# A change to a kernel

A Trainium2 kernel in Tile. Each change is traced through the code before it is run; then its result is given, and at the end why.

## The inputs

From the reference program:

~~~python
D_MODEL = 2048
BATCH = 1
SEQ = 512
DEPTH = 2
N_MIXERS = 2
N_SSD_LAYERS = (DEPTH + 1) // 2
N_SB_LAYERS = DEPTH // 2
PLE_DIM = 256
SSD_EXPAND = 2
SSD_D_INNER = SSD_EXPAND * D_MODEL
SSD_HEAD_DIM = 64
SSD_N_HEADS = SSD_D_INNER // SSD_HEAD_DIM
SSD_N_GROUPS = 8
SSD_HEADS_PER_GROUP = SSD_N_HEADS // SSD_N_GROUPS
SSD_D_STATE = 128
SSD_D_CONV = 4
SSD_CHUNK = 128
SSD_CONV_DIM = SSD_D_INNER + 2 * SSD_N_GROUPS * SSD_D_STATE
SSD_IN_DIM = SSD_D_INNER + SSD_CONV_DIM + SSD_N_HEADS
SB_HEAD_DIM = 128
SB_N_HEADS = D_MODEL // SB_HEAD_DIM
SB_WIDTH = SB_N_HEADS * SB_HEAD_DIM
SB_QBLOCK = 128
NORM_EPS = 1e-6
GATED_NORM_EPS = 1e-5
kernel_name = "ssd_stickbreaking_interleaved_ple"
_drawn_inputs = setup_inputs
def setup_inputs(seed: int = 0) -> dict:
    key = jax.random.key(seed)
    ks = jax.random.split(key, 24)
    f32 = jnp.float32
    nrm = lambda k, shape, sc: jax.random.normal(k, shape, f32) * sc
    dt0 = jnp.exp(jax.random.uniform(ks[7], (N_SSD_LAYERS, SSD_N_HEADS), f32)
                  * (math.log(0.1) - math.log(0.001)) + math.log(0.001))
    return {
        "x": nrm(ks[0], (BATCH, SEQ, D_MODEL), 1.0),
        "p": nrm(ks[1], (DEPTH, BATCH, SEQ, PLE_DIM), 1.0),
        "norm_w": 1.0 + nrm(ks[2], (DEPTH, D_MODEL), 0.02),
        "ssd_in_w": nrm(ks[3], (N_SSD_LAYERS, D_MODEL, SSD_IN_DIM), D_MODEL ** -0.5),
        "ssd_conv_w": nrm(ks[4], (N_SSD_LAYERS, SSD_D_CONV, SSD_CONV_DIM), SSD_D_CONV ** -0.5),
        "ssd_conv_b": nrm(ks[5], (N_SSD_LAYERS, SSD_CONV_DIM), 0.02),
        "ssd_dt_bias": dt0 + jnp.log(-jnp.expm1(-dt0)),
        "ssd_a_log": jnp.log(jax.random.uniform(ks[8], (N_SSD_LAYERS, SSD_N_HEADS), f32, 1.0, 16.0)),
        "ssd_d": 1.0 + nrm(ks[9], (N_SSD_LAYERS, SSD_N_HEADS), 0.02),
        "ssd_gnorm_w": 1.0 + nrm(ks[10], (N_SSD_LAYERS, SSD_D_INNER), 0.02),
        "ssd_out_w": nrm(ks[11], (N_SSD_LAYERS, SSD_D_INNER, D_MODEL), SSD_D_INNER ** -0.5),
        "sb_in_w": nrm(ks[12], (N_SB_LAYERS, D_MODEL, 4 * SB_WIDTH), D_MODEL ** -0.5),
        "sb_qn_w": 1.0 + nrm(ks[13], (N_SB_LAYERS, SB_HEAD_DIM), 0.02),
        "sb_kn_w": 1.0 + nrm(ks[14], (N_SB_LAYERS, SB_HEAD_DIM), 0.02),
        "sb_out_w": nrm(ks[15], (N_SB_LAYERS, SB_WIDTH, D_MODEL), SB_WIDTH ** -0.5),
        "ple_norm_w": 1.0 + nrm(ks[16], (DEPTH, D_MODEL), 0.02),
        "ple_gate_w": nrm(ks[17], (DEPTH, D_MODEL, D_MODEL), D_MODEL ** -0.5),
        "ple_proj_w": nrm(ks[18], (DEPTH, PLE_DIM, D_MODEL), 0.5 * PLE_DIM ** -0.5),
    }
def setup_inputs(seed=0):
    import zlib
    import numpy as np
    out = dict(_drawn_inputs(seed))
    spreads = {}
    factors = {'ssd_conv_b': 2.789,
     'ssd_d': 5.352,
     'ssd_gnorm_w': 4.082,
     'sb_qn_w': 8.0,
     'sb_kn_w': 8.0,
     'ple_norm_w': 8.0}
    for name, (base, spread) in spreads.items():
        noise = np.random.default_rng([zlib.crc32(name.encode()), seed]).standard_normal(out[name].shape)
        drawn = base * np.exp(spread * noise) if base else spread * noise
        out[name] = __import__('jax').numpy.asarray(drawn.astype(out[name].dtype))
    for name, factor in factors.items():
        out[name] = (out[name] * factor).astype(out[name].dtype)
    return out
~~~

## The kernel

This version passes the check below. Parts that the changes do not touch are left out, as marked.

~~~python
from contextlib import ExitStack
import numpy as np
import concourse.bass as bass
import concourse.tile as tile
from concourse import mybir
from concourse._compat import with_exitstack
F32 = mybir.dt.float32
F32R = mybir.dt.float32r
AF = mybir.ActivationFunctionType
ALU = mybir.AluOpType
PSUM = bass.MemoryType.PSUM
DRAM = bass.MemoryType.DRAM
P = 128
T = 512
D = 2048
KT = D // P
NG = 8
HG = 8
NH = 64
NC = 4
AH = 16
EARLY = 5
EARLY_SB = 8
LN_SET = "natural_log_exp_and_others"
class Flow:
    def __init__(self, tc):
        self.tc, self.t, self.prev, self.jobs = tc, 0.0, None, []
    def _queue(self, ins, us):
        if self.prev is not None:
            self.tc.add_manual_dep(
                ins.ins,
                self.prev,
                mybir.DependencyInfo(mybir.DependencyClass.NoSync, mybir.DependencyReason.DATA),
                reason="order",
            )
        self.prev = ins.ins.name
        self.t += us
    def mm(self, out, lhsT, rhs, start=True, stop=True):
        n = int(np.prod(rhs.shape[1:]))
        rows = n if rhs.dtype == F32R else 4 * n
        self._queue(self.tc.nc.tensor.matmul(out, lhsT, rhs, start=start, stop=stop), rows / 2370.0)
    def transpose(self, out, src, ident):
        self._queue(self.tc.nc.tensor.transpose(out, src, ident), 0.22)
    def spawn(self, job):
        entry = [self.t, job]
        self.jobs.append(entry)
        self._run(entry)
    def _run(self, entry):
        while entry[0] <= self.t:
            try:
                entry[0] = self.t + next(entry[1])
            except StopIteration:
                self.jobs.remove(entry)
                return
    def poll(self):
        for entry in list(self.jobs):
            self._run(entry)
    def drain(self):
        while self.jobs:
            self.t = max(self.t, min(e[0] for e in self.jobs))
            self.poll()
@with_exitstack
def trunk(
    ctx: ExitStack, tc: tile.TileContext, xT, pT, vecs, hvecs, consts, w_dt, w_in, w_out, w_sb, w_v, w_sbo, w_gate, w_ple, out
):
    nc = tc.nc
    V, S, G = nc.vector, nc.scalar, nc.gpsimd
    fl = Flow(tc)
    cpool = ctx.enter_context(tc.tile_pool(name="cpool", bufs=1))
    act = ctx.enter_context(tc.tile_pool(name="act", bufs=1))
    wp = ctx.enter_context(tc.tile_pool(name="wp", bufs=3))
    rp = ctx.enter_context(tc.tile_pool(name="rp", bufs=1))
    mmp = ctx.enter_context(tc.tile_pool(name="mmp", bufs=4, space=PSUM))
    pxp = ctx.enter_context(tc.tile_pool(name="pxp", bufs=4, space=PSUM))
    dram = ctx.enter_context(tc.tile_pool(name="dram", bufs=1, space=DRAM))
    y_d = dram.tile([32 * P, T], F32, name="y_d")
    o_d = dram.tile([AH * P, T], F32, name="o_d")
    ac_d = dram.tile([NH, T], F32, name="ac_d")
    h_d = dram.tile([EARLY * P, T], F32, name="h_d")
    def px(name="px"):
        return pxp.tile([P, T], F32, tag="px", name=name)
    S.preload_act_table_set("exp_and_others")
    cst = cpool.tile([P, 4, P], F32, name="cst")
    vec = cpool.tile([P, 410], F32, name="vec")
    hv = cpool.tile([NH, 2], F32, name="hv")
    nc.sync.dma_start(vec, vecs)
    ident, tri, up, ones = cst[:, 0, :], cst[:, 1, :], cst[:, 2, :], cst[:, 3, :]
    cstr = cpool.tile([P, 4, P], F32R, name="cstr")
    up_r, low_r, r128, r512 = (cstr[:, i, :] for i in range(4))
    nw = [vec[:, 0:16], vec[:, 16:32]]
    plw = [vec[:, 32:48], vec[:, 48:64]]
    gnw = vec[:, 64:96]
    dsk = vec[:, 96:128]
# ... lines 94 to 96 left out
    eps6 = cpool.tile([P, 2], F32, name="eps6")
    V.memset(eps6[:, 0:1], 1e-6)
    V.memset(eps6[:, 1:2], 1e-5)
    onesd = cpool.tile([P, P], F32, name="onesd")
    V.memset(onesd, 1.0 / D)
    def block(src, offset=4000):
        with tc.high_priority(offset=offset):
            raw = wp.tile([P, 8, P], F32, tag="raw", name="raw", bufs=2)
            nc.sync.dma_start(raw, src)
            wh = wp.tile([P, 8, P], F32R, tag="wh", name="wh")
            S.copy(wh, raw)
            wl = wp.tile([P, 8, P], F32R, tag="wl", name="wl")
            V.tensor_tensor(wl, raw, wh.bitcast(F32), op=ALU.subtract)
        return wh, wl
    def split(dst_h, dst_l, src, scale=None):
        if scale is None:
            S.copy(dst_h, src)
            V.tensor_tensor(dst_l, src, dst_h.bitcast(F32), op=ALU.subtract)
        else:
            S.activation(dst_h, src, AF.Copy, scale=scale)
            V.scalar_tensor_tensor(dst_l, src, scale, dst_h.bitcast(F32), op0=ALU.mult, op1=ALU.subtract)
    def act_tiles(k):
        return (
            act.tile([P, T], F32R, tag=f"ah{k}", name=f"ah{k}"),
            act.tile([P, T], F32R, tag=f"al{k}", name=f"al{k}"),
        )
    def staged(pool, tags, src, k0, k1):
        acts = []
        for k in range(k0, k1):
            tag, bufs = tags[k % len(tags)]
            raw = pool.tile([P, T], F32, tag=tag, name="stg", bufs=bufs)
            nc.sync.dma_start(raw, src[k * P : (k + 1) * P, :])
            acts.append(act_tiles(k % KT))
            split(*acts[-1], raw)
        return acts
    def mm3(ps, wh, wl, xh, xl, start=True, stop=True):
        fl.mm(ps, wh, xh, start=start, stop=False)
        fl.mm(ps, wh, xl, start=False, stop=False)
        fl.mm(ps, wl, xh, start=False, stop=stop)
    def mm2(ps, w, xh, xl, start=True, stop=True):
        fl.mm(ps, w, xh, start=start, stop=False)
        fl.mm(ps, w, xl, start=False, stop=stop)
    def unit(src, acts):
        ps = mmp.tile([P, T], F32, tag="mm", name="mm")
        n = len(acts)
        for b in range(n // 8):
            wh, wl = block(src[:, 8 * b : 8 * b + 8, :])
            for k in range(8):
                kk = 8 * b + k
                mm3(ps, wh[:, k, :], wl[:, k, :], acts[kk][0], acts[kk][1], kk == 0, kk == n - 1)
                fl.poll()
        return ps
    def rsqrt(dst, ps, eps):
        a = rp.tile([P, T], F32, tag="rsa", name="rsa")
        S.activation(a, ps, AF.Ln, bias=eps)
        S.activation(dst, a, AF.Exp, scale=-0.5)
        V.tensor_tensor(a, dst, dst, op=ALU.mult)
        V.scalar_tensor_tensor(a, ps, eps, a, op0=ALU.add, op1=ALU.mult)
        V.tensor_scalar(a, a, -0.5, 1.5, op0=ALU.mult, op1=ALU.add)
        V.tensor_tensor(dst, dst, a, op=ALU.mult)
    def act_set(name):
        with tc.high_priority(offset=100000):
            tc.keep_in_program_order(S.preload_act_table_set(name))
    def silu(dst, half, tmp):
        S.activation(tmp, half, AF.Tanh)
        S.activation(tmp, tmp, AF.Identity, bias=1.0)
        G.tensor_tensor(dst, half, tmp, op=ALU.mult)
    def row_scale(rbc, ssq, delay):
        yield delay
        ps = px("px_n")
        fl.mm(ps, onesd, ssq)
        rsqrt(rbc, ps, eps6[:, 0:1])
    def start_row_scale(ssq, delay=5.0):
        rbc = rp.tile([P, T], F32, tag="rbc", name="rbc", bufs=2)
        fl.spawn(row_scale(rbc, ssq, delay))
        return rbc
    with ExitStack() as st:
        sp = st.enter_context(tc.tile_pool(name="sp", bufs=1))
        def tmp(name):
            return sp.tile([P, T], F32, tag="tmp", name=name, bufs=3)
        acts = []
        ssq = rp.tile([P, T], F32, tag="ssq", name="ssq")
        xs_ = []
        for k in range(KT):
            xk = sp.tile([P, T], F32, tag=f"xc{k % 4}", name="xk", bufs=2)
            nc.sync.dma_start(xk, xT[k * P : (k + 1) * P, :])
            xs_.append(xk)
            if k == 0:
                dwh, dwl = block(w_dt, 0)
            elif k == 1:
                bwh, bwl = block(w_in[0][:, 0:8, :], 0)
                nc.sync.dma_start(cst, consts)
                nc.sync.dma_start(hv, hvecs)
            elif k == 6:
                bw2 = block(w_in[0][:, 8:16, :], 0)
            ah, al = act_tiles(k)
            split(ah, al, xk, scale=nw[0][:, k : k + 1])
            acts.append((ah, al))
            if k == 0:
                S.activation(ssq, xk, AF.Square)
            else:
                sq = tmp("sq")
                S.activation(sq, xk, AF.Square)
                (G if k % 2 else V).tensor_tensor(ssq, ssq, sq, op=ALU.add)
        V.tensor_copy(up_r, up)
        V.tensor_copy(low_r, tri)
        V.tensor_scalar(r128, ones, 1.0 / 128.0, None, op0=ALU.mult)
        V.tensor_scalar(r512, ones, 1.0 / 512.0, None, op0=ALU.mult)
        psd = mmp.tile([P, T], F32, tag="mm", name="psd")
        psB = mmp.tile([P, T], F32, tag="mm", name="psB")
# ... lines 207 to 213 left out
        rbc = start_row_scale(ssq, 0.5)
        fl.drain()
        dtt = sp.tile([P, NC, NH], F32, name="dtt")
        adtt = sp.tile([P, NC, NH], F32, name="adtt")
        act_ = sp.tile([P, NC, NH], F32, name="act_")
        dte = sp.tile([P, NC, NH], F32, name="dte")
        cdb = sp.tile([P, NC, NH], F32, name="cdb")
        def dt_job():
            def d_(name, tag):
                return sp.tile([NH, T], F32, tag=tag, name=name)
# ... lines 224 to 238 left out
            na = sp.tile([NH, 1], F32, name="na")
# ... lines 240 to 265 left out
        for i in range(2):
            xr = sp.tile([P, T + 3], F32, name=f"xr{i}")
# ... lines 268 to 270 left out
        def conv(ps, u, dst):
            nonlocal n_conv
            xr = xrs[n_conv % 2]
            n_conv += 1
            V.tensor_tensor(xr[:, 3 : T + 3], ps, rbc, op=ALU.mult)
            cv = tmp("cv")
            S.activation(cv, xr[:, 3 : T + 3], AF.Identity, bias=cb[:, u : u + 1], scale=cw[:, u, 3:4])
            for tap in (2, 1, 0):
                V.scalar_tensor_tensor(cv, xr[:, tap : tap + T], cw[:, u, tap : tap + 1], cv, op0=ALU.mult, op1=ALU.add)
            silu(dst, cv, tmp("sg"))
        def scan(g, BT, CT, xc, zs):
# ... lines 282 to 284 left out
            for c in range(NC):
# ... lines 286 to 288 left out
                xd = sp.tile([P, HG, 64], F32, tag=f"xdt{c}", name=f"xdt{c}")
# ... lines 290 to 296 left out
                if c < NC - 1:
                    w_ = sp.tile([P, HG, 64], F32, tag="xw", name="xw")
                    G.tensor_tensor(w_, xd, dte[:, c, hs].unsqueeze(2).broadcast_to([P, HG, 64]), op=ALU.mult)
                    wh_ = sp.tile([P, T], F32R, tag="xwh", name="xwh")
                    wl_ = sp.tile([P, T], F32R, tag="xwl", name="xwl")
                    split(wh_, wl_, w_.rearrange("p h q -> p (h q)"))
                    xw.append((wh_, wl_))
                if c == 1:
# ... lines 305 to 308 left out
                    scT = sp.tile([P, NC, P], F32, tag="scT", name="scT")
# ... lines 310 to 315 left out
                    Bh = sp.tile([P, (NC - 1) * P], F32R, tag="Bh", name="Bh")
                    Bl = sp.tile([P, (NC - 1) * P], F32R, tag="Bl", name="Bl")
                    split(Bh, Bl, psb[:, : (NC - 1) * P])
                yield 4.0
                if c >= 1:
# ... lines 321 to 324 left out
                    sc = sp.tile([P, HG, 64], F32, tag=f"st{e}", name=f"st{e}")
# ... lines 326 to 333 left out
            sacc = sp.tile([P, T], F32, tag="sacc", name="sacc")
            ys = []
            for i in range(4):
                eA = sp.tile([P, T - P], F32, tag="eA", name="eA", bufs=2)
                Ms = []
                for hh in range(2):
                    h = g * HG + 2 * i + hh
                    ab = sp.tile([P, T], F32, tag="ab", name="ab", bufs=2)
                    nc.sync.dma_start(ab, ac_d[h : h + 1, :].broadcast_to([P, T]))
                    M = sp.tile([P, NC, P], F32, tag="Mt", name="M", bufs=4)
# ... lines 344 to 368 left out
                y = sp.tile([P, T], F32, tag="y", name="y", bufs=2)
                u = 4 * g + i
                V.scalar_tensor_tensor(y, xc[i], dsk[:, u : u + 1], psy, op0=ALU.mult, op1=ALU.add)
                G.tensor_tensor(y[:, P:], y[:, P:], eA, op=ALU.add)
                V.tensor_tensor(zs[i], y, zs[i], op=ALU.mult)
                ys.append(zs[i])
                if i == 0:
                    S.activation(sacc, ys[i], AF.Square)
                else:
                    sq = tmp("sq")
                    S.activation(sq, ys[i], AF.Square)
                    G.tensor_tensor(sacc, sacc, sq, op=ALU.add)
            yield 7.0
            psn = px("px_gn")
            sh = sp.tile([P, T], F32R, tag="Mt", name="sh", bufs=4)
            sl = sp.tile([P, T], F32R, tag="Mt", name="sl", bufs=4)
            split(sh, sl, sacc)
            yield 2.0
            mm2(psn, r512, sh, sl)
            rg = sp.tile([P, T], F32, tag="rg", name="rg")
            rsqrt(rg, psn, eps6[:, 1:2])
            for i in range(4):
                u = 4 * g + i
                V.scalar_tensor_tensor(ys[i], ys[i], gnw[:, u : u + 1], rg, op0=ALU.mult, op1=ALU.mult)
                nc.sync.dma_start(y_d[u * P : (u + 1) * P, :], ys[i])
        for g in range(NG):
            u0, c0 = 10 * g, 6 * g
            BT = sp.tile([P, T], F32, tag="BT", name="BT", bufs=2)
            CT = sp.tile([P, T], F32, tag="CT", name="CT", bufs=2)
            conv(psB if g == 0 else unit(w_in[u0], acts), c0, BT)
            if g == 0:
                fl.spawn(dt_job())
            conv(unit(w_in[u0 + 1], acts), c0 + 1, CT)
            xc = []
            for i in range(4):
                ps = unit(w_in[u0 + 2 + i], acts)
                xi = sp.tile([P, T], F32, tag=f"xc{i}", name=f"xc{i}", bufs=2)
                conv(ps, c0 + 2 + i, xi)
                xc.append(xi)
            zs = [None] * 4
            fl.spawn(scan(g, BT, CT, xc, zs))
            for i in range(4):
                ps = unit(w_in[u0 + 6 + i], acts)
                zi = sp.tile([P, T], F32, tag=f"zs{i}", name=f"zs{i}")
                V.scalar_tensor_tensor(zi, ps, 0.5, rbc, op0=ALU.mult, op1=ALU.mult)
                silu(zi, zi, tmp("sg"))
                zs[i] = zi
        acts = staged(sp, [(f"xc{i}", 2) for i in range(4)], y_d, 0, KT)
        for j in range(EARLY):
            ps = unit(w_out[j][:, :KT, :], acts)
            hx = sp.tile([P, T], F32, tag="BT", name="hx", bufs=2)
            nc.sync.dma_start(hx, xT[j * P : (j + 1) * P, :])
            V.tensor_tensor(hx, ps, hx, op=ALU.add)
            nc.sync.dma_start(h_d[j * P : (j + 1) * P, :], hx)
        fl.drain()
    lp = ctx.enter_context(tc.tile_pool(name="lp", bufs=1, reuse_waits="tile"))
    h = []
    def add_sq(lq, ssq, j):
        if j == 0:
            S.activation(ssq, h[j], AF.Square)
        else:
            sq = lq.tile([P, T], F32, tag="sq2", name="sq2", bufs=2)
            S.activation(sq, h[j], AF.Square)
            G.tensor_tensor(ssq, ssq, sq, op=ALU.add)
    def norm_acts(w):
        acts = []
        for k in range(KT):
            ah, al = act_tiles(k)
            split(ah, al, h[k], scale=w[:, k : k + 1])
            acts.append((ah, al))
        return acts
    def ple(lq, layer, ssq):
        acts = norm_acts(plw[layer])
        rbc = start_row_scale(ssq)
        pr = lq.tile([P, 2, T], F32, tag="pr", name="pr")
        nc.sync.dma_start(pr, pT[layer].rearrange("(k p) t -> p k t", p=P))
        ph = lq.tile([P, 2, T], F32R, tag="ph", name="ph")
        pl = lq.tile([P, 2, T], F32R, tag="pl", name="pl")
        split(ph, pl, pr)
        nssq = rp.tile([P, T], F32, tag="ssq", name="ssq")
        for j in range(KT):
            if j % 4 == 0:
                vh, vl = block(w_ple[layer, j // 4])
            psp = px("px_p")
            for k in range(2):
                kk = 2 * (j % 4) + k
                mm3(psp, vh[:, kk, :], vl[:, kk, :], ph[:, k, :], pl[:, k, :], k == 0, k == 1)
            ps = unit(w_gate[layer, j], acts)
            gt = lq.tile([P, T], F32, tag="gt", name="gt", bufs=2)
            V.tensor_tensor(gt, ps, rbc, op=ALU.mult)
            S.activation(gt, gt, AF.Sigmoid)
            V.tensor_tensor(gt, psp, gt, op=ALU.mult)
            V.tensor_tensor(h[j], h[j], gt, op=ALU.add)
            if layer == 0:
                add_sq(lq, nssq, j)
            else:
                nc.sync.dma_start(out[j * P : (j + 1) * P, :], h[j])
        return nssq
    with ExitStack() as st:
        lq = st.enter_context(tc.tile_pool(name="lq0", bufs=1, reuse_waits="tile"))
        for j in range(KT):
            h.append(lp.tile([P, T], F32, tag=f"h{j}", name=f"h{j}"))
            nc.sync.dma_start(h[j], (h_d if j < EARLY else xT)[j * P : (j + 1) * P, :])
        ssq = rp.tile([P, T], F32, tag="ssq", name="ssq")
        for j in range(EARLY, KT):
            ps = unit(w_out[j][:, :KT, :], acts)
            V.tensor_tensor(h[j], ps, h[j], op=ALU.add)
        acts = staged(lq, [("stg", 4)], y_d, KT, 2 * KT)
        for j in range(KT):
            ps = unit(w_out[j][:, KT:, :], acts)
            V.tensor_tensor(h[j], ps, h[j], op=ALU.add)
            add_sq(lq, ssq, j)
        ssq = ple(lq, 0, ssq)
    with ExitStack() as st:
        ap = st.enter_context(tc.tile_pool(name="ap", bufs=1, reuse_waits="tile"))
        acts = norm_acts(nw[1])
        act_set(LN_SET)
        rbc = start_row_scale(ssq, 12.0)
        qsc = ap.tile([P, 1], F32, name="qsc")
        V.tensor_scalar(qsc, qnw, 1.0 / float(np.sqrt(128.0)), None, op0=ALU.mult)
        rT = ap.tile([P, NC], F32, name="rT")
        def token_scale():
            yield 20.0
            pt = px("px_rt")
            for c in range(NC):
                fl.transpose(pt[:, c * P : (c + 1) * P], rbc[:, c * P : (c + 1) * P], ident)
            V.tensor_copy(rT, pt.rearrange("p (c l) -> p c l", l=P)[:, :, 0])
        fl.spawn(token_scale())
        def values(m):
            pv = [mmp.tile([P, T], F32, tag="mm", name="pv") for _ in range(NC)]
            ws = {}
            steps = [(k, c) for k in range(12) for c in range(NC)] + [(k, c) for c in range(NC) for k in range(12, KT)]
            vh = ap.tile([P, NC - 1, T], F32R, tag="vh", name="vh")
            vl = ap.tile([P, NC - 1, T], F32R, tag="vl", name="vl")
            v3 = ap.tile([P, T], F32, tag="v3", name="v3")
            for k, c in steps:
                if k // 2 not in ws:
                    wh, wl = block(w_v[m][:, k // 2, :].rearrange("p (a b) -> p a b", b=P))
                    ws[k // 2] = tuple(w.rearrange("p a b -> p (a b)").rearrange("p (k n) -> p k n", n=T) for w in (wh, wl))
                wh, wl = ws[k // 2]
                cs = slice(c * P, (c + 1) * P)
                xh, xl = acts[k][0][:, cs], acts[k][1][:, cs]
                fl.mm(pv[c], xh, wh[:, k % 2, :], start=k == 0, stop=False)
                fl.mm(pv[c], xl, wh[:, k % 2, :], start=False, stop=False)
                fl.mm(pv[c], xh, wl[:, k % 2, :], start=False, stop=k == KT - 1)
                fl.poll()
                if k == KT - 1:
                    if c < NC - 1:
                        split(vh[:, c, :], vl[:, c, :], pv[c], scale=rT[:, c : c + 1])
                    else:
                        V.tensor_scalar(v3, pv[c], rT[:, c : c + 1], None, op0=ALU.mult)
            return vh, vl, v3
        def normed(ps, w, tag, done):
            q = ap.tile([P, T], F32, tag="qs", name="qs", bufs=2)
            V.tensor_tensor(q, ps, rbc, op=ALU.mult)
            sq = ap.tile([P, T], F32, tag="e", name="sq3", bufs=2)
            S.activation(sq, q, AF.Square)
            sh = ap.tile([P, T], F32R, tag="sqh", name="sqh")
            sl = ap.tile([P, T], F32R, tag="sql", name="sql")
            split(sh, sl, sq)
            yield 5.0
            pn = px("px_qn")
            mm2(pn, r128, sh, sl)
            r = rp.tile([P, T], F32, tag="rsb", name="rq")
            rsqrt(r, pn, eps6[:, 0:1])
            V.scalar_tensor_tensor(q, q, w, r, op0=ALU.mult, op1=ALU.mult)
            qh = ap.tile([P, T], F32R, tag=tag + "h", name=tag + "h")
            ql = ap.tile([P, T], F32R, tag=tag + "l", name=tag + "l")
            split(qh, ql, q)
            done[tag] = (q, qh, ql)
        def attend(hd, done, vals):
# ... lines 540 to 547 left out
            def scores(i):
# ... lines 549 to 555 left out
                e = ap.tile([P, T], F32, tag="e", name="e", bufs=2)[:, :n]
# ... lines 557 to 559 left out
                lb = ap.tile([P, n], F32, tag=f"lb{i}", name=f"lb{i}")
                V.scalar_tensor_tensor(lb, pz, 0.0, e, op0=ALU.min, op1=ALU.subtract)
                lm = ap.tile([P, T], F32, tag="lm", name="lm", bufs=2)[:, :n]
# ... lines 563 to 568 left out
                if i < NC - 1:
                    V.tensor_tensor(lm[:, P:], lm[:, P:], A[i + 1][2], op=ALU.add)
                    ah = ap.tile([P, n], F32R, tag=f"lmh{i}", name=f"lmh{i}")
                    al = ap.tile([P, n], F32R, tag=f"lml{i}", name=f"lml{i}")
                    split(ah, al, lm)
                    A[i] = (ah, al, lm)
                else:
                    A[i] = (None, None, lm)
            def rest(i):
                n = T - i * P
                pr = px("px_r")[:, :n]
# ... lines 580 to 595 left out
            def split_att(i):
                n = T - i * P
                th = ap.tile([P, n], F32R, tag=f"lmh{i}", name=f"th{i}")
                tl = ap.tile([P, n], F32R, tag=f"lml{i}", name=f"tl{i}")
                split(th, tl, att[i])
                att[i] = (th, tl)
            scores(3)
            yield 2.5
            scores(2)
            yield 4.0
            rest(3)
            scores(1)
            yield 5.0
            rest(2)
            scores(0)
            yield 5.0
            rest(1)
            split_att(2)
            yield 4.0
            rest(0)
            split_att(1)
            split_att(0)
            yield 6.0
            while "g" not in done:
                yield 1.0
            gs = done["g"]
            po = px("px_av")
            hs = slice((hd % 4) * P, (hd % 4 + 1) * P)
            for i in range(NC - 1):
                mm3(po[:, i * P :], vh[:, i, hs], vl[:, i, hs], att[i][0], att[i][1], i == 0, False)
            fl.mm(po[:, (NC - 1) * P :], v3[:, hs], att[NC - 1], False, True)
            V.tensor_tensor(gs, po, gs, op=ALU.mult)
            nc.sync.dma_start(o_d[hd * P : (hd + 1) * P, :], gs)
        for hd in range(AH):
            if hd % 4 == 0:
                vals = values(hd // 4)
            done = {}
            fl.spawn(normed(unit(w_sb[3 * hd], acts), qsc, "qn", done))
            fl.spawn(normed(unit(w_sb[3 * hd + 1], acts), knw, "kn", done))
            fl.spawn(attend(hd, done, vals))
            ps = unit(w_sb[3 * hd + 2], acts)
            gs = ap.tile([P, T], F32, tag="gs", name="gs", bufs=2)
            V.tensor_tensor(gs, ps, rbc, op=ALU.mult)
            S.activation(gs, gs, AF.Silu)
            act_set(LN_SET)
            done["g"] = gs
        half = staged(ap, [("stg", 3)], o_d, 0, 8)
        for j in range(EARLY_SB):
            ps = unit(w_sbo[j][:, :8, :], half)
            V.tensor_tensor(h[j], ps, h[j], op=ALU.add)
        fl.drain()
    with ExitStack() as st:
        lq = st.enter_context(tc.tile_pool(name="lq1", bufs=1, reuse_waits="tile"))
        acts = half + staged(lq, [("stg", 4)], o_d, 8, KT)
        ssq = rp.tile([P, T], F32, tag="ssq", name="ssq")
        for j in range(KT):
            early = j < EARLY_SB
            ps = unit(w_sbo[j][:, 8:, :] if early else w_sbo[j], acts[8:] if early else acts)
            V.tensor_tensor(h[j], ps, h[j], op=ALU.add)
            add_sq(lq, ssq, j)
        ple(lq, 1, ssq)
        fl.drain()
_OUT = ((D, T), "float32")
def _units(w, cols):
    k = w.shape[0] // P
    return np.ascontiguousarray(w[:, cols].reshape(k, P, -1, P).transpose(2, 1, 0, 3))
def _layout(i):
    def cols(v, n):
        return v.reshape(n, P).T
    di, gn = 4096, 1024
    in_w = i["ssd_in_w"][0]
    order, corder = [], []
    for g in range(NG):
        b, c, x = di + di + g * P, di + di + gn + g * P, di + g * 512
        order += list(range(b, b + P)) + list(range(c, c + P)) + list(range(x, x + 512))
        order += list(range(g * 512, g * 512 + 512))
        corder += list(range(b - di, b - di + P)) + list(range(c - di, c - di + P)) + list(range(x - di, x - di + 512))
    order, corder = np.array(order), np.array(corder)
    sb = np.array([s * D + hd * P + d for hd in range(AH) for s in (0, 1, 3) for d in range(P)])
    wv = i["sb_in_w"][0][:, 2 * D : 3 * D].reshape(KT, P, 4, T).transpose(2, 1, 0, 3).reshape(4, P, 8, 8 * P)
    w_dt = in_w[:, di + 6144 :].reshape(KT, P, NH).transpose(1, 0, 2).reshape(P, 8, P)
    cw = i["ssd_conv_w"][0][:, corder].reshape(4, 48, P).transpose(2, 1, 0).reshape(P, 192)
    vecs = [
        cols(i["norm_w"][0], 16), cols(i["norm_w"][1], 16), cols(i["ple_norm_w"][0], 16), cols(i["ple_norm_w"][1], 16),
        cols(i["ssd_gnorm_w"][0], 32), cols(np.repeat(i["ssd_d"][0], 64), 32),
        cols(i["ssd_conv_b"][0][corder], 48), cw,
        i["sb_qn_w"][0][:, None], i["sb_kn_w"][0][:, None], np.zeros((P, 40), np.float32),
    ]
    q = np.arange(P)
    consts = np.stack(
        [q[:, None] == q[None], q[:, None] <= q[None], q[:, None] > q[None], np.ones((P, P), bool)], axis=1
    ).astype(np.float32)
    ple = i["ple_proj_w"].reshape(2, 2, P, 4, 4, P).transpose(0, 3, 2, 4, 1, 5).reshape(2, 4, P, 8, P)
    arrays = {
        "xT": i["x"][0].T, "pT": i["p"][:, 0].transpose(0, 2, 1), "vecs": np.concatenate(vecs, axis=1),
        "hvecs": np.stack([i["ssd_dt_bias"][0], i["ssd_a_log"][0]], axis=1), "consts": consts,
        "w_dt": w_dt, "w_in": _units(in_w, order), "w_out": _units(i["ssd_out_w"][0], slice(None)),
        "w_sb": _units(i["sb_in_w"][0], sb), "w_v": wv, "w_sbo": _units(i["sb_out_w"][0], slice(None)),
        "w_gate": np.stack([_units(i["ple_gate_w"][n], slice(None)) for n in range(2)]), "w_ple": ple,
    }
    return {k: np.ascontiguousarray(v) for k, v in arrays.items()}
def kernel(**inputs):
    import concourse.bacc as _bacc
    from concourse.bass_utils import run_bass_kernel_spmd as _run
    laid = _layout({k: np.asarray(v) for k, v in inputs.items()})
    nc = _bacc.Bacc("TRN2", target_bir_lowering=False, num_devices=1)
    arrays, args = {}, []
    for name, a in laid.items():
        arrays[f"in_{name}"] = a
        args.append(nc.dram_tensor(f"in_{name}", a.shape, mybir.dt.from_np(a.dtype), kind="ExternalInput").ap())
    args.append(nc.dram_tensor("out_0", _OUT[0], F32, kind="ExternalOutput").ap())
    with tile.TileContext(nc) as tc:
        trunk(tc, *args)
    r = _run(nc, [arrays], core_ids=[0])
    return np.ascontiguousarray(r.results[0]["out_0"].T)[None]
~~~

## The check

Each version is built for the chip and then run in the instruction-level simulator with its race detector on. The run must end, and the outputs must be finite and agree with the reference within bounds. A version can fail by a data race, a semaphore race, a deadlock, NaN or inf, wrong values, a read of memory that it has not written, or a refusal by the build. The simulator fills memory that was never written with NaN and refuses most reads of bytes that still belong to an earlier tile. Tile gives a tile its slot at its first write; tiles of one tag take their slots in the order in which the code first writes them, while other ready work may be reordered; a deadlock over slots is found when the kernel is built.

## Change 1, to the kernel above

~~~diff
--- before.py
+++ after.py
@@ -12,6 +12,7 @@
 DRAM = bass.MemoryType.DRAM
 P = 128
 T = 512
+H = T // 2
 D = 2048
 KT = D // P
 NG = 8
@@ -19,7 +20,8 @@
 NH = 64
 NC = 4
 AH = 16
-EARLY = 5
+EARLY = 6
+SP = 4
 EARLY_SB = 8
 LN_SET = "natural_log_exp_and_others"
 class Flow:
@@ -35,10 +37,10 @@
             )
         self.prev = ins.ins.name
         self.t += us
-    def mm(self, out, lhsT, rhs, start=True, stop=True):
+    def mm(self, out, lhsT, rhs, start=True, stop=True, **kw):
         n = int(np.prod(rhs.shape[1:]))
         rows = n if rhs.dtype == F32R else 4 * n
-        self._queue(self.tc.nc.tensor.matmul(out, lhsT, rhs, start=start, stop=stop), rows / 2370.0)
+        self._queue(self.tc.nc.tensor.matmul(out, lhsT, rhs, start=start, stop=stop, **kw), rows / 2370.0)
     def transpose(self, out, src, ident):
         self._queue(self.tc.nc.tensor.transpose(out, src, ident), 0.22)
     def spawn(self, job):
@@ -61,7 +63,7 @@
             self.poll()
 @with_exitstack
 def trunk(
-    ctx: ExitStack, tc: tile.TileContext, xT, pT, vecs, hvecs, consts, w_dt, w_in, w_out, w_sb, w_v, w_sbo, w_gate, w_ple, out
+    ctx: ExitStack, tc: tile.TileContext, xT, pT, vecs, hvecs, consts, w_dt, w_in, w_oe, w_op, w_sb, w_v, w_se, w_sp, w_gate, w_ple, out
 ):
     nc = tc.nc
     V, S, G = nc.vector, nc.scalar, nc.gpsimd
@@ -101,7 +103,7 @@
     V.memset(onesd, 1.0 / D)
     def block(src, offset=4000):
         with tc.high_priority(offset=offset):
-            raw = wp.tile([P, 8, P], F32, tag="raw", name="raw", bufs=2)
+            raw = wp.tile([P, 16, P], F32, tag="raw", name="raw", bufs=2)[:, :8, :]
             nc.sync.dma_start(raw, src)
             wh = wp.tile([P, 8, P], F32R, tag="wh", name="wh")
             S.copy(wh, raw)
@@ -146,6 +148,85 @@
                 mm3(ps, wh[:, k, :], wl[:, k, :], acts[kk][0], acts[kk][1], kk == 0, kk == n - 1)
                 fl.poll()
         return ps
+    def wforms(src):
+        with tc.high_priority(offset=4000):
+            F = wp.tile([P, 8, 2, P], F32, tag="raw", name="raw", bufs=2)
+            nc.sync.dma_start(F.rearrange("p (a b) g m -> p a b (g m)", b=2)[:, :, 0, :], src)
+            V.tensor_tensor(F[:, 1], F[:, 0], F[:, 2], op=ALU.subtract)
+            V.tensor_tensor(
+                F[:, 2:6].rearrange("p (a b) g m -> p a b (g m)", b=2)[:, :, 1, :],
+                F[:, 4].rearrange("p g m -> p (g m)").unsqueeze(1).broadcast_to([P, 2, 2 * P]),
+                F[:, 0:2].rearrange("p a g m -> p a (g m)"),
+                op=ALU.add,
+            )
+            V.tensor_tensor(F[:, 7], F[:, 6], F[:, 5], op=ALU.subtract)
+            out = []
+            for tag, a, b, pool in (("", 1, 5, wp), ("3", 5, 8, wq)):
+                wh = pool.tile([P, 2 * (b - a), P], F32R, tag="wh" + tag, name="wh")
+                wl = pool.tile([P, 2 * (b - a), P], F32R, tag="wl" + tag, name="wl")
+                raw = F[:, a:b].rearrange("p a g m -> p (a g) m")
+                S.copy(wh, raw)
+                V.tensor_tensor(wl, raw, wh.bitcast(F32), op=ALU.subtract)
+                out += [(wh, wl, 2 * i) for i in range(b - a)]
+        return out
+    def xforms(raw, i, acts):
+        for q in range(2):
+            split(*acts[2 * i + q], raw[:, 2 * q : 2 * q + 2].rearrange("p a t -> p (a t)"))
+        V.tensor_tensor(
+            raw[:, 4:6], raw[:, 0:1].broadcast_to([P, 2, H]), raw[:, 1:3], op=ALU.subtract
+        )
+        V.tensor_tensor(raw[:, 6], raw[:, 2], raw[:, 4], op=ALU.subtract)
+        V.tensor_tensor(raw[:, 7], raw[:, 3], raw[:, 6], op=ALU.subtract)
+        th = tp.tile([P, 4, H], F32R, tag=f"th{i}", name=f"th{i}")
+        tl = tp.tile([P, 4, H], F32R, tag=f"tl{i}", name=f"tl{i}")
+        split(th, tl, raw[:, 4:8])
+        return th, tl
+    def pair(src, acts, forms, k0, rest, emit, xy=None):
+        xy = xy or (mmp, "mm")
+        Z, W = (mmp.tile([P, 2, H], F32, tag="mm", name="mm") for _ in range(2))
+        X, Y = (xy[0].tile([P, 2, H], F32, tag=xy[1], name="mm") for _ in range(2))
+        begun = set()
+        def seven(bank, half, w, g, xh, xl):
+            wh, wl, i = w
+            for a, b in ((wh, xh), (wh, xl), (wl, xh)):
+                fl.mm(bank[:, half], a[:, i + g, :], b, start=bank.name not in begun, stop=False, skip_group_check=True)
+                begun.add(bank.name)
+        for b in range(len(forms) // 2):
+            S3, A11, S1, A22, S2, A12, S4 = wforms(src[:, b, :].rearrange("p (a n) -> p a n", a=4))
+            for n in range(7):
+                for g in range(2):
+                    i = 2 * b + g
+                    (ah, al), (bh, bl) = acts[k0 + 2 * i], acts[k0 + 2 * i + 1]
+                    th, tl = forms[i]
+                    lo, hi = slice(0, H), slice(H, T)
+                    seven(*(
+                        (Z, 1, A11, g, ah[:, hi], al[:, hi]),
+                        (W, 1, S3, g, th[:, 1], tl[:, 1]),
+                        (W, 0, S1, g, th[:, 0], tl[:, 0]),
+                        (Z, 0, S2, g, th[:, 2], tl[:, 2]),
+                        (X, 1, A12, g, bh[:, hi], bl[:, hi]),
+                        (X, 0, S4, g, bh[:, lo], bl[:, lo]),
+                        (Y, 1, A22, g, th[:, 3], tl[:, 3]),
+                    )[n])
+                fl.poll()
+        E = tp.tile([P, 4, H], F32, tag="E", name="E")
+        S.copy(E[:, 1], Z[:, 1])
+        U2 = tp.tile([P, H], F32, tag="U2", name="U2")
+        V.tensor_tensor(U2, Z[:, 0], E[:, 1], op=ALU.add)
+        V.tensor_tensor(E[:, 0:4:3], W, U2.unsqueeze(1).broadcast_to([P, 2, H]), op=ALU.add)
+        V.tensor_tensor(E[:, 2], W[:, 0], E[:, 3], op=ALU.add)
+        for o, ps in ((0, X), (1, Y)):
+            flat = ps.rearrange("p a t -> p (a t)")
+            for b in range(len(rest) // 8):
+                wh, wl = block(src[:, len(forms) // 2 + o + b, :].rearrange("p (k n) -> p k n", n=P))
+                for k in range(8):
+                    xh, xl = acts[rest[8 * b + k]]
+                    for a, x in ((wh, xh), (wh, xl), (wl, xh)):
+                        fl.mm(flat, a[:, k, :], x, start=False, stop=False, skip_group_check=True)
+                    fl.poll()
+            a = 2 if rest or o == 0 else 1
+            V.tensor_tensor(E[:, 2 * o + 2 - a : 2 * o + 2], ps[:, 2 - a : 2], E[:, 2 * o + 2 - a : 2 * o + 2], op=ALU.add)
+            emit(o, E[:, 2 * o : 2 * o + 2].rearrange("p a t -> p (a t)"))
     def rsqrt(dst, ps, eps):
         a = rp.tile([P, T], F32, tag="rsa", name="rsa")
         S.activation(a, ps, AF.Ln, bias=eps)
@@ -415,7 +496,7 @@
                 zs[i] = zi
         acts = staged(sp, [(f"xc{i}", 2) for i in range(4)], y_d, 0, KT)
         for j in range(EARLY):
-            ps = unit(w_out[j][:, :KT, :], acts)
+            ps = unit(w_oe[j], acts)
             hx = sp.tile([P, T], F32, tag="BT", name="hx", bufs=2)
             nc.sync.dma_start(hx, xT[j * P : (j + 1) * P, :])
             V.tensor_tensor(hx, ps, hx, op=ALU.add)
@@ -430,54 +511,89 @@
             sq = lq.tile([P, T], F32, tag="sq2", name="sq2", bufs=2)
             S.activation(sq, h[j], AF.Square)
             G.tensor_tensor(ssq, ssq, sq, op=ALU.add)
-    def norm_acts(w):
+    def norm_acts(w, k0=0):
         acts = []
-        for k in range(KT):
+        for k in range(k0, KT):
             ah, al = act_tiles(k)
             split(ah, al, h[k], scale=w[:, k : k + 1])
             acts.append((ah, al))
         return acts
+    def raw_forms():
+        return tp.tile([P, 8, H], F32, tag="U", name="U")
+    def staged_forms(src, k0, k1):
+        acts, forms = [act_tiles(k % KT) for k in range(k0, k1)], []
+        for i in range((k1 - k0) // 2):
+            U = raw_forms()
+            for q in range(2):
+                k = k0 + 2 * i + q
+                nc.sync.dma_start(U[:, 2 * q : 2 * q + 2].rearrange("p a t -> p (a t)"), src[k * P : (k + 1) * P, :])
+            forms.append(xforms(U, i, acts))
+        return acts, forms
+    def add_h(ssq=None, lq=None, j0=0):
+        def emit(o, e):
+            j = j0 + o
+            V.tensor_tensor(h[j], h[j], e, op=ALU.add)
+            if ssq is not None:
+                add_sq(lq, ssq, j)
+        return emit
     def ple(lq, layer, ssq):
-        acts = norm_acts(plw[layer])
+        w = plw[layer]
+        acts, forms = [act_tiles(k) for k in range(2 * SP)], []
+        for i in range(SP):
+            U = raw_forms()
+            for q in range(2):
+                k = 2 * i + q
+                S.activation(
+                    U[:, 2 * q : 2 * q + 2].rearrange("p a t -> p (a t)"), h[k], AF.Copy, scale=w[:, k : k + 1]
+                )
+            forms.append(xforms(U, i, acts))
+        acts += norm_acts(w, 2 * SP)
         rbc = start_row_scale(ssq)
-        pr = lq.tile([P, 2, T], F32, tag="pr", name="pr")
-        nc.sync.dma_start(pr, pT[layer].rearrange("(k p) t -> p k t", p=P))
         ph = lq.tile([P, 2, T], F32R, tag="ph", name="ph")
         pl = lq.tile([P, 2, T], F32R, tag="pl", name="pl")
-        split(ph, pl, pr)
+        for k in range(2):
+            pr = lq.tile([P, T], F32, tag="sq2", name="pr", bufs=2)
+            nc.sync.dma_start(pr, pT[layer][k * P : (k + 1) * P, :])
+            split(ph[:, k, :], pl[:, k, :], pr)
         nssq = rp.tile([P, T], F32, tag="ssq", name="ssq")
-        for j in range(KT):
-            if j % 4 == 0:
-                vh, vl = block(w_ple[layer, j // 4])
-            psp = px("px_p")
-            for k in range(2):
-                kk = 2 * (j % 4) + k
-                mm3(psp, vh[:, kk, :], vl[:, kk, :], ph[:, k, :], pl[:, k, :], k == 0, k == 1)
-            ps = unit(w_gate[layer, j], acts)
-            gt = lq.tile([P, T], F32, tag="gt", name="gt", bufs=2)
-            V.tensor_tensor(gt, ps, rbc, op=ALU.mult)
-            S.activation(gt, gt, AF.Sigmoid)
-            V.tensor_tensor(gt, psp, gt, op=ALU.mult)
-            V.tensor_tensor(h[j], h[j], gt, op=ALU.add)
-            if layer == 0:
-                add_sq(lq, nssq, j)
-            else:
-                nc.sync.dma_start(out[j * P : (j + 1) * P, :], h[j])
+        for jj in range(KT // 2):
+            psps = []
+            for o in range(2):
+                j = 2 * jj + o
+                if j % 4 == 0:
+                    vh, vl = block(w_ple[layer, j // 4])
+                psp = px("px_p")
+                for k in range(2):
+                    kk = 2 * (j % 4) + k
+                    mm3(psp, vh[:, kk, :], vl[:, kk, :], ph[:, k, :], pl[:, k, :], k == 0, k == 1)
+                psps.append(psp)
+            def emit(o, e):
+                j = 2 * jj + o
+                V.tensor_tensor(e, e, rbc, op=ALU.mult)
+                S.activation(e, e, AF.Sigmoid)
+                V.tensor_tensor(e, psps[o], e, op=ALU.mult)
+                V.tensor_tensor(h[j], h[j], e, op=ALU.add)
+                if layer == 0:
+                    add_sq(lq, nssq, j)
+                else:
+                    nc.sync.dma_start(out[j * P : (j + 1) * P, :], h[j])
+            pair(w_gate[layer, jj], acts, forms, 0, range(2 * SP, KT), emit)
         return nssq
     with ExitStack() as st:
+        wq = st.enter_context(tc.tile_pool(name="wq0", bufs=2, reuse_waits="tile"))
+        tp = st.enter_context(tc.tile_pool(name="tp0", bufs=1, reuse_waits="tile"))
         lq = st.enter_context(tc.tile_pool(name="lq0", bufs=1, reuse_waits="tile"))
         for j in range(KT):
             h.append(lp.tile([P, T], F32, tag=f"h{j}", name=f"h{j}"))
             nc.sync.dma_start(h[j], (h_d if j < EARLY else xT)[j * P : (j + 1) * P, :])
         ssq = rp.tile([P, T], F32, tag="ssq", name="ssq")
         for j in range(EARLY, KT):
-            ps = unit(w_out[j][:, :KT, :], acts)
+            ps = unit(w_oe[j], acts)
             V.tensor_tensor(h[j], ps, h[j], op=ALU.add)
-        acts = staged(lq, [("stg", 4)], y_d, KT, 2 * KT)
-        for j in range(KT):
-            ps = unit(w_out[j][:, KT:, :], acts)
-            V.tensor_tensor(h[j], ps, h[j], op=ALU.add)
-            add_sq(lq, ssq, j)
+        acts, forms = staged_forms(y_d, KT, KT + 2 * SP)
+        acts += staged(lq, [("sq2", 2)], y_d, KT + 2 * SP, 2 * KT)
+        for j in range(0, KT, 2):
+            pair(w_op[j // 2], acts, forms, 0, range(2 * SP, KT), add_h(ssq, lq, j), (pxp, "px"))
         ssq = ple(lq, 0, ssq)
     with ExitStack() as st:
         ap = st.enter_context(tc.tile_pool(name="ap", bufs=1, reuse_waits="tile"))
@@ -641,24 +757,36 @@
             done["g"] = gs
         half = staged(ap, [("stg", 3)], o_d, 0, 8)
         for j in range(EARLY_SB):
-            ps = unit(w_sbo[j][:, :8, :], half)
+            ps = unit(w_se[j], half)
             V.tensor_tensor(h[j], ps, h[j], op=ALU.add)
         fl.drain()
     with ExitStack() as st:
+        wq = st.enter_context(tc.tile_pool(name="wq1", bufs=2, reuse_waits="tile"))
+        tp = st.enter_context(tc.tile_pool(name="tp1", bufs=1, reuse_waits="tile"))
         lq = st.enter_context(tc.tile_pool(name="lq1", bufs=1, reuse_waits="tile"))
-        acts = half + staged(lq, [("stg", 4)], o_d, 8, KT)
+        acts, forms = staged_forms(o_d, 8, KT)
+        acts = half + acts
         ssq = rp.tile([P, T], F32, tag="ssq", name="ssq")
-        for j in range(KT):
-            early = j < EARLY_SB
-            ps = unit(w_sbo[j][:, 8:, :] if early else w_sbo[j], acts[8:] if early else acts)
-            V.tensor_tensor(h[j], ps, h[j], op=ALU.add)
-            add_sq(lq, ssq, j)
+        for j in range(0, KT, 2):
+            pair(
+                w_sp[j // 2], acts, forms, 8, () if j < EARLY_SB else range(8), add_h(ssq, lq, j), (pxp, "px")
+            )
         ple(lq, 1, ssq)
         fl.drain()
 _OUT = ((D, T), "float32")
 def _units(w, cols):
     k = w.shape[0] // P
     return np.ascontiguousarray(w[:, cols].reshape(k, P, -1, P).transpose(2, 1, 0, 3))
+def _pairs(w, strassen, rest):
+    u = _units(w, slice(None))
+    a, b = u[0::2], u[1::2]
+    blocks = []
+    for k in range(0, len(strassen), 4):
+        ka, kb = strassen[k : k + 4 : 2], strassen[k + 1 : k + 4 : 2]
+        blocks.append(np.concatenate([b[:, :, ka], a[:, :, ka], b[:, :, kb], a[:, :, kb]], axis=2))
+    for k in range(0, len(rest), 8):
+        blocks += [a[:, :, rest[k : k + 8]], b[:, :, rest[k : k + 8]]]
+    return np.ascontiguousarray(np.stack([x.reshape(x.shape[0], P, 8 * P) for x in blocks], axis=2))
 def _layout(i):
     def cols(v, n):
         return v.reshape(n, P).T
@@ -689,16 +817,19 @@
     arrays = {
         "xT": i["x"][0].T, "pT": i["p"][:, 0].transpose(0, 2, 1), "vecs": np.concatenate(vecs, axis=1),
         "hvecs": np.stack([i["ssd_dt_bias"][0], i["ssd_a_log"][0]], axis=1), "consts": consts,
-        "w_dt": w_dt, "w_in": _units(in_w, order), "w_out": _units(i["ssd_out_w"][0], slice(None)),
-        "w_sb": _units(i["sb_in_w"][0], sb), "w_v": wv, "w_sbo": _units(i["sb_out_w"][0], slice(None)),
-        "w_gate": np.stack([_units(i["ple_gate_w"][n], slice(None)) for n in range(2)]), "w_ple": ple,
+        "w_dt": w_dt, "w_in": _units(in_w, order), "w_oe": _units(i["ssd_out_w"][0][:D], slice(None)),
+        "w_op": _pairs(i["ssd_out_w"][0][D:], list(range(2 * SP)), list(range(2 * SP, KT))),
+        "w_sb": _units(i["sb_in_w"][0], sb), "w_v": wv, "w_se": _units(i["sb_out_w"][0][: 8 * P, : EARLY_SB * P], slice(None)),
+        "w_sp": _pairs(i["sb_out_w"][0], list(range(8, KT)), list(range(8))),
+        "w_gate": np.stack([_pairs(i["ple_gate_w"][n], list(range(2 * SP)), list(range(2 * SP, KT))) for n in range(2)]),
+        "w_ple": ple,
     }
     return {k: np.ascontiguousarray(v) for k, v in arrays.items()}
 def kernel(**inputs):
     import concourse.bacc as _bacc
     from concourse.bass_utils import run_bass_kernel_spmd as _run
     laid = _layout({k: np.asarray(v) for k, v in inputs.items()})
-    nc = _bacc.Bacc("TRN2", target_bir_lowering=False, num_devices=1)
+    nc = _bacc.Bacc("TRN2", target_bir_lowering=False, num_devices=1, dynamic_dma_scratch_size=1024)
     arrays, args = {}, []
     for name, a in laid.items():
         arrays[f"in_{name}"] = a
~~~

### Trace

1. Hunks in order.
- Constants: `H = 256`, `EARLY` 5→6 (resizes `h_d`), `SP = 4`.
- `Flow.mm` passes extra keywords to matmul.
- `trunk` takes `w_oe, w_op, w_se, w_sp`.
- `block`: tag `raw` grows to [P,16,P], 8 KiB, sliced to 8.
- New `wforms` (tags `raw`, `wh`, `wl`, `wh3`, `wl3`), `xforms` (`th{i}`, `tl{i}`), and `pair` (four PSUM tiles, `E`, `U2`).
- `norm_acts` gets a start index; `raw_forms` (`U`), `staged_forms` and `add_h` are new.
- `ple` is rewritten over pairs of outputs; `pr` and some staging use tag `sq2`.
- Both projection phases open `wq` and `tp`.
- Host: `_pairs`, new arrays, DMA scratch 1024.

2. Host layout. Each of `_pairs`' four-part blocks is `b[ka], a[ka], b[kb], a[kb]`, where `a` holds even output units and `b` odd ones. Two K tiles make each part, giving 8·128 columns. Stacking at axis 2 gives (8, P, blocks, 1024). For `w_op`, 8 Strassen tiles give blocks 0 and 1, and 8 rest tiles give block 2 (a) and block 3 (b). `src[:, len(forms) // 2 + o + b, :]` reads 2+0 and 2+1. The indices agree. `w_sp` has the same count; early outputs pass `()`, and `w_se` supplies their first eight K tiles.

3. Weight forms. The DMA fills F0=A21, F2=A11, F4=A22, F6=A12. The next lines make F1=A21−A11, then F3=A22+A21 and F5=A22+A21−A11, then F7=A12−F5. The middle instruction writes slots 3 and 5 and reads 4, 0 and 1, so there is no overlap. Slices 1:5 and 5:8 return S3, A11, S1, A22 and S2, A12, S4, exactly the unpacking order.

4. Activation forms. Slots 0–3 are B11, B12, B21, B22. Slots 4 and 5 become B11−B12 and B11−B21; slot 6 is B21−B11+B12; slot 7 is B22−slot 6. All four are written before `split(th, tl, raw[:, 4:8])`. For b=0, g=0,1 the pair reads acts 0,1 and 2,3; for b=1, g=1 it reads 6,7, matching `strassen[k : k + 4 : 2]`. With k0=8 the last is acts 14,15.

5. Do the seven products recombine? U2 = S2·(B21−B11+B12)+A11·B12.
- E0 = S1(B11−B12)+U2, plus X0 = S4·B21: the B12 terms cancel and A11B11+A12B21 remains.
- E1 + X1 = A11B12+A12B22.
- E3 = (A21−A11)(B11−B21)+U2 = −A22B11+A22B21+(A21+A22)B12. Adding Y1 leaves A21B12+A22B22.
- E2 = W0+E3, formed before Y is added, is A21B11+A22B21.
`E[:, 0:4:3]` addresses exactly 0 and 3. The algebra is exact.

6. PSUM bits. Each tile is 2·256·4 = 2048 bytes, one bank. Z first receives half 1 with start; the Trainium skill's PSUM page says this clears the whole bank's bits, so half 0 overwrites at its first unstarted matmul. The same holds for W and X. Y half 0 has no Strassen product: the first rest matmul over `flat` overwrites it while half 1 accumulates. With no rest, `a = 1` for o=1 reads only half 1, so unwritten Y half 0 is never read.

7. Could `bank.name not in begun` confuse the four tiles, all asked for as `name="mm"`? If `.name` returned the requested string, W, X and Y would never start. The code shown asks for that name for many simultaneous tiles (`pv`, `px`), but does not show whether the handle's name is made unique. This stays a residual risk, since the printed lines do not establish a collision. No matmul sets stop; that skill page gives `last_mm` no observable effect, and `skip_group_check=True` is passed.

8. Engine operands. `U2` reads one PSUM and one SBUF input; so do the W combinations, the additions into E, and `psps[o]` times e. No VectorE instruction has two PSUM inputs, and GpSimd gets only SBUF in `add_sq`. Matmul outputs are 256 or 512 fp32 columns inside one bank.

9. Slots. In `ple`, a pair takes all four `mm` slots; the next pair's Z waits only for readers of the old Z, which need no later matmul. Projections use two `mm` and two `px`. In `ple`, two `psps` and one `px_n` make three of four. `vh` stays live across two pairs and holds one of three `wh` slots; each `wforms` or `block` needs one of the remaining two and releases it before a third is required. `E`, `U` and `th{i}` with one buffer wait only on earlier work. No cycle appears.

10. Is `rbc` written in code before the first `emit`? The delay is 5.0. The Strassen part alone queues 2·7·2·3 = 84 matmuls at 256/2370, about 9.1, with polls between. `row_scale` is therefore emitted first. Its read of `ssq` also precedes `nssq`'s first write.

11. Act tiles are listed up front, but slots come at first writes, which follow the last units using the older tags. `half` holds tags 0–7 while `staged_forms(o_d, 8, KT)` writes 8–15. `h_d` has six row blocks, and reads use `j < EARLY`, also six.

12. Space, bytes per partition, in the `lq0` phase:
- `cpool`: 2048+1664+32+2048+32+512 = 6336, visible tiles padded.
- `act` 65536; `wp` 16384+24576 = 40960; `rp` 10240; `lp` 32768. Running total 155840.
- `wq` 4·3072 = 12288; `tp` 32768+8192+4096+1024 = 46080; `lq` 4096+8192 = 12288.
The total is 226496. The SBUF page gives 224 KiB active, 229376. Taking the scratch argument as 1024 bytes per partition leaves 228352, so 1856 remain. The omitted lines could hold small constants; the printed sum fits. `lq1` has the same tags. In the SSD and attention phases the `raw` growth of 8192 is below the 15360 released by that reading of the scratch change. All printed DMAs issue from sync, so none needs software rings.

13. Weighing. No certain fault was found in arithmetic, initialization, ordering or slots. The riskiest new access is accumulation into banks that start only once; `start=bank.name not in begun` closes it provided names are distinct. Tight SBUF space is second. The forecast is that the version passes, with numerical error modest because each form is split again into high and low parts.

Verdict before the run: it passes the check (chance of passing: 77 in 100).

### Result

The version passed the check. It also gave the right result on a Trainium2 chip.

## Why change 1 passed

A near version read memory that it had not written, or went out of bounds:

~~~text
RuntimeError: Attempt to read data for psum tensor mm_19908 (id: 582) accessed memory that's potentially conflicting with
  - px_r_19637 (line 83, id: 572)
~~~

From that version to this one:

~~~diff
--- before.py
+++ after.py
@@ -225,7 +225,7 @@
                         fl.mm(flat, a[:, k, :], x, start=False, stop=False, skip_group_check=True)
                     fl.poll()
-            e = E[:, 2 * o : 2 * o + 2].rearrange("p a t -> p (a t)")
-            V.tensor_tensor(e, flat, e, op=ALU.add)
-            emit(o, e)
+            a = 2 if rest or o == 0 else 1
+            V.tensor_tensor(E[:, 2 * o + 2 - a : 2 * o + 2], ps[:, 2 - a : 2], E[:, 2 * o + 2 - a : 2 * o + 2], op=ALU.add)
+            emit(o, E[:, 2 * o : 2 * o + 2].rearrange("p a t -> p (a t)"))
     def rsqrt(dst, ps, eps):
         a = rp.tile([P, T], F32, tag="rsa", name="rsa")
~~~

The weakest place is the final read of bank Y in `pair`. The seven products write only `Y, 1`; half 0 is filled only by the `rest` matmuls over `flat`. The first four pairs of the attention output projection (j = 0, 2, 4, 6) pass `()`, so in them `Y[:, 0]` is never written.

The near version added the whole `flat`. The message reports a read of `mm_19908` conflicting with `px_r_19637`. `px_r` comes from `rest` in the attention phase, and in this projection X and Y are named `mm` but come from `(pxp, "px")`. Both halves of X are always written, and both halves of Y where `rest` is given, so the tensor is Y of an early pair, its half 0 still holding bytes of an attention tile.

`a = 2 if rest or o == 0 else 1` limits the early o=1 read to `ps[:, 1:2]`. E2 needs nothing from Y, since A21B11+A22B21 is already complete. With `rest` present, the first `flat` matmul overwrites half 0: Y's single start cleared the whole bank's bits, as the PSUM page states, and half 0 has had no write since.

The deciding rule comes from the check and the message: most reads of bytes still belonging to an earlier tile are refused, this one among them. On a chip the near version would likely add stale attention data to E2; not run.

The trace in hindsight. The forecast was right. Step 6 decided it: with no rest, "`a = 1` for o=1 reads only half 1", precisely the line the near version lacked. Step 7 is false where it says the passing code "asks for that name for many simultaneous tiles (`pv`, `px`)": those four tiles are requested as `pv`, and `px` calls carry names such as `px_p`. Its doubt whether `.name` is distinct was left open; the message prints a suffixed name, `mm_19908`, and the passing values fit distinct names. Step 12's total of 226496 recounts correctly; it rested on a guessed meaning of the scratch argument and on omitted constants. The accepted build settles that the space suffices.

To carry over. When a product scheme leaves one half of an accumulator bank to be filled by an optional remainder loop, check the final read for the case in which that loop is empty.
